# A change to a kernel

A Trainium2 kernel in Tile. Each change is traced through the code before it is run; then its result is given, and at the end why.

## The inputs

From the reference program:

~~~python
D_MODEL = 1024
BATCH = 1
SEQ = 512
DEPTH = 2
N_MIXERS = 2
EPS = 1e-6
NEG_INF = -1e30
HG_HEADS = 8
HG_DK = 128
HG_DV = D_MODEL // HG_HEADS
HG_CHUNK = 64
NSA_HEADS = 16
NSA_KV = 4
NSA_GROUP = NSA_HEADS // NSA_KV
NSA_HD = D_MODEL // NSA_HEADS
CMP_LEN = 32
CMP_STRIDE = 16
SEL_LEN = 64
SEL_TOPK = 16
WINDOW = 512
Q_BLOCK = 32
FORCED_SCORE = 1e4
D_FF = 2816
CONV_W = 3
DEPTH_2 = 1
FFN_RES_WEIGHT = 0.5
CONV_DIM = D_MODEL
CONV_K = 3
GLA_HEADS = 4
GLA_DK = D_MODEL // 2 // GLA_HEADS
GLA_DV = D_MODEL // GLA_HEADS
GLA_QK = GLA_HEADS * GLA_DK
GLA_V = GLA_HEADS * GLA_DV
GATE_RANK = 16
GATE_TAU = 16.0
CHUNK = 64
IN_SIZES = (CONV_DIM, CONV_DIM, CONV_DIM, GLA_QK, GLA_QK, GLA_V, GATE_RANK, GLA_V, D_MODEL, D_MODEL)
IN_COLS = sum(IN_SIZES)
SPLIT_POINTS = tuple(int(s) for s in np.cumsum(IN_SIZES)[:-1])
_drawn_inputs = setup_inputs
def setup_inputs(seed=0):
    out = dict(first_inputs(seed))
    for name, value in second_inputs(seed + 1).items():
        if name != "x":
            out[name + "_2"] = value
    return out
def setup_inputs(seed=0):
    import zlib
    import numpy as np
    out = dict(_drawn_inputs(seed))
    spreads = {}
    factors = {'norm_mix': 4.277,
     'norm_ffn': 4.864,
     'hg_gnorm': 8.0,
     'nsa_cmp_pe': 4.323,
     'ffn_conv_b': 7.454,
     'norm_ffn1_g_2': 5.104,
     'norm_mix_g_2': 2.9,
     'gate_b_2': 4.664,
     'gla_norm_g_2': 96.659,
     'norm_ffn2_g_2': 36.008,
     'final_norm_g_2': 20.286}
    for name, (base, spread) in spreads.items():
        noise = np.random.default_rng([zlib.crc32(name.encode()), seed]).standard_normal(out[name].shape)
        drawn = base * np.exp(spread * noise) if base else spread * noise
        out[name] = __import__('jax').numpy.asarray(drawn.astype(out[name].dtype))
    for name, factor in factors.items():
        out[name] = (out[name] * factor).astype(out[name].dtype)
    return out
~~~

## The kernel

This version passes the check below. Parts that the changes do not touch are left out, as marked.

~~~python
import heapq
from contextlib import ExitStack
import numpy as np
import concourse.bacc as bacc
import concourse.bass as bass
import concourse.tile as tile
from concourse import mybir
from concourse.bass_utils import run_bass_kernel_spmd
from concourse.masks import make_identity
F32 = mybir.dt.float32
F32R = mybir.dt.float32r
I32 = mybir.dt.int32
AF = mybir.ActivationFunctionType
OP = mybir.AluOpType
# ... lines 15 to 17 left out
KT = 8
DFF = 2816
FT = 22
EPS = 1e-6
# ... lines 22 to 27 stand in the diff
        self.done = False
class Weave:
    def __init__(self):
# ... lines 31 to 34 left out
    def spawn(self, gen, delay=0.0):
        task = Task(gen)
        self.n += 1
        heapq.heappush(self.q, (self.t + delay, self.n, task))
        return task
# ... lines 40 to 54 left out
    def wait(self, task):
        assert not self.busy
        while not task.done:
            self.t = max(self.t, self.q[0][0])
            self._step()
    def wait_in(self, task):
        while not task.done:
            yield 0.5
class Builder:
    def __init__(self, tc, I, out, ctx):
        self.tc = tc
        self.nc = tc.nc
        self.I = I
        self.out = out
        self.wv = Weave()
        self.sb = ctx.enter_context(tc.tile_pool(name="sb", bufs=1))
# ... lines 71 to 76 stand in the diff
    def big(self, tag, dt=F32):
        return self.t([128, 8, 512], tag, 1, dt)
    def w2(self, dt=F32):
        return self.t([128, 512], "w2", W2_BUFS, dt)
    def pg(self, shape=None):
        self.nm += 1
        return self.ps.tile(shape or [128, 512], F32, name=f"pg_{self.nm}", tag="g", bufs=4)
    def pa(self, i, shape=None):
        self.nm += 1
        return self.ps.tile(shape or [128, 512], F32, name=f"pa{i}_{self.nm}", tag=f"a{i}", bufs=1)
# ... lines 87 to 94 left out
    def w_dma(self):
# ... lines 96 to 99 left out
        ap, r0, nk, c0, ncol = self.wb[i]
        raw = self.t([128, nk, ncol], "raw", RAW_BUFS)
        src = ap[r0 * 128:(r0 + nk) * 128, c0:c0 + ncol].rearrange("(k p) m -> p k m", p=128)
        self.nc.sync.dma_start(raw, src)
        self.w_raw[i] = raw
    def w_split(self, i, slow=True):
# ... lines 106 to 108 left out
        while i != self.w_split_i:
            yield 0.3
        _, _, nk, _, ncol = self.wb[i]
        raw = self.w_raw.pop(i)
# ... lines 113 to 125 stand in the diff
        self.w_dma()
        self.w_dma()
        for i in range(HL_BUFS):
            self.w_task[i] = self.wv.spawn(self.w_split(i))
    def w_get(self, want):
        i = self.w_use_i
        assert self.wb[i][1:] == want[1:] and str(self.wb[i][0]) == str(want[0]), (self.wb[i], want)
        self.w_use_i += 1
        self.wv.wait(self.w_task.pop(i))
        return self.w_hl.pop(i)
# ... lines 136 to 150 left out
        mm(o, wh, xh, start=first, stop=False)
        mm(o, wh, xl, start=False, stop=False)
        mm(o, wl, xh, start=False, stop=last)
    def fm(self, X, jobs, halves=False, kint=False, waits=()):
        xh, xl = X
        got = [(self.w_get(b), b, ev) for b, ev in jobs]
        parts = HALVES if halves else FULL
        for i, (lo, hi) in enumerate(parts):
            n = hi - lo
            if halves and i < len(waits):
                self.wv.wait(waits[i])
            for (h, l), b, ev in got:
                nk, ncol = b[2], b[4]
                mts = [(m, min(128, ncol - m * 128)) for m in range((ncol + 127) // 128)]
                groups = [mts] if kint else [[m] for m in mts]
                for grp in groups:
                    pss = [self.pg() for _ in grp]
                    for k in range(nk):
                        for (m, mw), p in zip(grp, pss):
                            c = slice(m * 128, m * 128 + mw)
                            self.mm3(p[:mw, :n], h[:, k, c], l[:, k, c], xh[:, k, lo:hi], xl[:, k, lo:hi],
                                     k == 0, k == nk - 1)
                            self.wv.pe(3 * n * 0.000424)
                    for (m, mw), p in zip(grp, pss):
                        ev(m, p, lo, hi)
                if i == len(parts) - 1:
                    self.w_done()
    def tm(self, X, jobs, halves=False, waits=()):
        xh, xl = X
        got = [(self.w_get(b), b, ev) for b, ev in jobs]
        order = [(j, t) for j in range(len(got)) for t in range(4)]
        if halves:
            order.sort(key=lambda a: (a[1] // 2, a[0]))
        for i, (j, t) in enumerate(order):
            if halves and i % (2 * len(got)) == 0 and i // (2 * len(got)) < len(waits):
                self.wv.wait(waits[i // (2 * len(got))])
            (h, l), b, ev = got[j]
            nk, n = b[2], b[4]
            p = self.pg()
            for k in range(nk):
                tk = slice(t * 128, t * 128 + 128)
                mm = self.nc.tensor.matmul
                mm(p[:, :n], xh[:, k, tk], h[:, k, :], start=k == 0, stop=False)
                mm(p[:, :n], xh[:, k, tk], l[:, k, :], start=False, stop=False)
                mm(p[:, :n], xl[:, k, tk], h[:, k, :], start=False, stop=k == nk - 1)
                self.wv.pe(3 * n * 0.000424)
            ev(t, p)
            if t == 3:
                self.w_done()
    def split(self, h, l, src, engine="act"):
        if engine == "act":
            self.nc.scalar.activation(h, src, AF.Copy)
        else:
            self.nc.vector.tensor_copy(h, src)
        self.nc.vector.tensor_tensor(l, src, h.bitcast(F32), op=OP.subtract)
    def norm_new(self, double=None):
        self.n_acc = self.w2()
        self.n_sq7 = self.w2()
        self.n_double = double
# ... lines 210 to 228 left out
    def norm_sum(self, lo, hi, ps, acc, sq7):
        mm = self.nc.tensor.matmul
        for j in range(lo // 128, hi // 128):
            c = slice(j * 128, j * 128 + 128)
            mm(ps[:, c], acc[:, c], self.ones, start=True, stop=False)
            mm(ps[:, c], sq7[:, c], self.ones, start=False, stop=True)
            self.wv.pe(0.43)
    def rstd(self, ps, lo, hi):
# ... lines 237 to 239 left out
        sums = ps.rearrange("p (j m) -> p j m", m=128)[:, a:b, 0]
        nc.scalar.activation(r[:, a:b], sums, AF.Sqrt, bias=self.eps, scale=1.0 / D)
        nc.vector.reciprocal(r[:, a:b], r[:, a:b])
        return r
    def bcast(self, ps, r, lo, hi):
        for j in range(lo // 128, hi // 128):
# ... lines 246 to 268 stand in the diff
            self.norm_sum(lo, hi, ps2, self.n_acc2, self.n_sq72)
        r = self.rstd(ps, lo, hi)
        if self.n_double is not None:
            a, b = lo // 128, hi // 128
            r2, t = self.t([128, 4], "rstd", 6), self.t([128, 4], "rstd", 6)
            nc.vector.tensor_tensor(t[:, a:b], r[:, a:b], r[:, a:b], op=OP.mult)
            nc.vector.tensor_tensor(t[:, a:b], t[:, a:b], ps2.rearrange("p (j m) -> p j m", m=128)[:, a:b, 0],
                                    op=OP.mult)
# ... lines 277 to 301 stand in the diff
        make_identity(nc, self.ident)
        self.ones = self.t([128, 128], "ones")
# ... lines 304 to 306 left out
    def params(self):
        I, nc = self.I, self.nc
        flat = lambda ap: ap.rearrange("a b -> (a b)") if len(ap.shape) == 2 else (
            ap.rearrange("a b c -> (a b c)") if len(ap.shape) == 3 else ap)
        groups = [
            [("c", 8), ("norm_mix", 16), ("hg_lb", 16), ("hg_gnorm", 1), ("norm_ffn", 16), ("final_norm", 8)],
# ... lines 313 to 321 left out
        for gi, g in enumerate(groups):
            n = sum(m for _, m in g)
            st = self.t([128, 128], "pst", 1)
# ... lines 325 to 338 left out
    def P(self, name, off=0, n=8):
        c = self.pcol[name] + off
        return self.PT[:, c:c + n]
# ... lines 342 to 366 left out
    def ada_mac(self, acc, w, k, first):
# ... lines 368 to 370 left out
        else:
            nc.vector.scalar_tensor_tensor(acc, w, self.cact[:, k:k + 1], acc, op0=OP.mult, op1=OP.add)
    def ada_first_load(self):
        self.ada0 = []
        src = self.I["ada_w"][0].rearrange("(k p) m -> p k m", p=128)
        for i, j in enumerate((2, 3, 0, 1)):
            w = self.big(f"b{i}")
            for k in (0, 4):
                self.nc.sync.dma_start(w[:, k:k + 4], src[:, k:k + 4, j * 512:j * 512 + 512])
            self.ada0.append((j, w))
    def ada_first(self):
        self.mod = self.t([128, 96], "mod")
        for i, (j, w) in enumerate(self.ada0):
            acc = self.w2()
# ... lines 385 to 391 stand in the diff
        def load():
            if todo:
                j, k = todo.pop(0)
                w = self.w2()
                self.nc.scalar.dma_start(w, src[:, k, j * 512:j * 512 + 512])
                tiles.append(w)
        load()
        load()
        yield 6.0
        for j in js:
            acc = self.w2()
            for k in range(KT):
# ... lines 404 to 410 stand in the diff
        c = layer * 48 + which * 8
        return self.mod[:, c:c + 8]
    def gs(self, name, layer, which):
        t = self.t([128, 8], "gs", 3)
        self.nc.vector.scalar_tensor_tensor(t, self.m(layer, which), 1.0, self.P(name, layer * 8),
                                            op0=OP.add, op1=OP.mult)
        return t
    def resid(self, first_mt, scale, norm):
        nc = self.nc
        def ev(m, p, lo, hi):
            mt = first_mt + m
            x = self.x[:, mt, lo:hi]
            sc = scale if isinstance(scale, float) else scale[:, mt:mt + 1]
            if scale == 1.0 and isinstance(scale, float):
                nc.vector.tensor_tensor(x, p[:, :hi - lo], x, op=OP.add)
            else:
                nc.vector.scalar_tensor_tensor(x, p[:, :hi - lo], sc, x, op0=OP.mult, op1=OP.add)
            if norm:
                self.norm_add(mt, lo, hi)
        return ev
    def out_proj(self, X, blocks, scale, norm=True, after_half=None, kint_first=True, nhalf=2):
        nb = len(blocks)
        nf = nb - nhalf if norm else nb
        for i in range(nf):
            self.fm(X, [(blocks[i], self.resid(i * 2, scale, norm))], kint=kint_first and i == 0)
        if not norm:
            return
        jobs = [(blocks[i], self.resid(i * 2, scale, norm)) for i in range(nf, nb)]
        b, base = jobs[-1]
        def ev(m, p, lo, hi):
            base(m, p, lo, hi)
            if m == 1:
# ... lines 443 to 460 stand in the diff
        self.hg_mask = {}
        masks = self.t([128, 8, 128], "hmask", 1, I32)
        for m in (0, 1, 2, 4, 8, 16, 32, 64):
# ... lines 464 to 466 left out
            else:
# ... lines 468 to 471 left out
                nc.gpsimd.affine_select(v[:, :, 1, :], v[:, :, 1, :], pattern=[[-2 * m, nb], [0, m]],
                                        compare_op=OP.is_ge, fill=0.0, base=0, channel_multiplier=1)
                nc.gpsimd.affine_select(v[:, :, 1, :], v[:, :, 1, :], pattern=[[2 * m, nb], [0, m]],
                                        compare_op=OP.is_ge, fill=0.0, base=m - 1, channel_multiplier=-1)
                src = f
# ... lines 477 to 483 stand in the diff
        for a in range(2):
            base = par * 6 + a * 3
            sl = lambda i: B[i // 8][:, i % 8, :]
            st.append(dict(h=pair * 2 + a, q=sl(base), k=sl(base + 1), f=sl(base + 2),
                           g=sl(12 + a * 2), sc=sl(13 + a * 2)))
        ch = lambda ap: ap.rearrange("p (c t) -> p c t", t=128)
        def scores(s, a, m):
            p = self.pa(a, [128, 4, 128])
# ... lines 492 to 496 left out
        for a, s in enumerate(st):
            nc.gpsimd.memset(s["sc"], 0.0)
        for a, s in enumerate(st):
            scores(s, a, 0)
        for a, s in enumerate(st):
# ... lines 502 to 504 left out
        yield 1.2
        m = 1
# ... lines 507 to 513 stand in the diff
                qv = s["q"].rearrange("p (b h m) -> p b h m", h=2, m=m)
                kv = s["k"].rearrange("p (b h m) -> p b h m", h=2, m=m)
# ... lines 516 to 518 left out
                                        T[:, :, 1:2].to_broadcast([128, nb, m]), op=OP.mult)
                T2 = s["g"][:, s["off"]:s["off"] + nb]
# ... lines 521 to 528 stand in the diff
            for c in range(3):
                nc.tensor.transpose(pt[:, c * 128:c * 128 + 128], s["k"][:, c * 128:c * 128 + 128], self.ident)
                self.wv.pe(0.11)
            kt = s["f"]
            nc.scalar.activation(kt[:, :384], pt[:, :384], AF.Copy)
            yield 0.5
            pk = self.pa(2)
            for c in range(3):
                mm(pk[:, c * 128:c * 128 + 128], kt[:, c * 128:c * 128 + 128], v[:, c, h * 128:h * 128 + 128],
                   start=True, stop=True)
                self.wv.pe(0.22)
            S_ = self.w2().rearrange("p (c d) -> p c d", d=128)
            nc.vector.tensor_copy(S_[:, 0], pk[:, 0:128])
            for c in (1, 2):
                nc.vector.scalar_tensor_tensor(S_[:, c], S_[:, c - 1], s["T"][:, c:c + 1],
                                               pk[:, c * 128:c * 128 + 128], op0=OP.mult, op1=OP.add)
            yield 0.8
            po = self.pa(3)
            for c in range(4):
                cc = slice(c * 128, c * 128 + 128)
                mm(po[:, cc], v[:, c, h * 128:h * 128 + 128], s["sc"][:, cc], start=True, stop=c == 0)
                self.wv.pe(0.22)
# ... lines 551 to 557 stand in the diff
            pr = self.pa(2)
            for j in range(4):
# ... lines 560 to 563 left out
        yield 0.5
        for a, s in enumerate(st):
            r = s["r"]
            nc.scalar.activation(r, r, AF.Sqrt, bias=self.eps, scale=1.0 / 128)
            nc.vector.reciprocal(r, r)
        yield 0.8
        for a, s in enumerate(st):
# ... lines 571 to 578 stand in the diff
        blk = lambda c: (w, 0, 8, c, 256)
        v = self.t([128, 4, 1024], "b0")
        o = self.big("b1")
        B = [self.big("b2"), self.big("b3")]
        def ev_v(i):
# ... lines 584 to 634 stand in the diff
        out = []
        for a, b in self.ROUNDS:
            for t in range(a, b, 2):
                out += [(up, 0, 8, t * 128, 256), (up, 0, 8, DFF + t * 128, 256)]
            out += [(down, a, b - a, i * 256, 256) for i in range(4)]
        return out
    def ffn(self, X, waits, up, down, scale, after, conv=None):
        nc = self.nc
# ... lines 643 to 648 stand in the diff
                edge = {}
                def ev_a(m, p, lo, hi):
                    n = hi - lo
                    f = t + m
                    if (m, 0) not in act:
                        act[m, 0] = self.w2()
                        if conv is not None:
                            act[m, 1] = self.w2()
                    s_ = act[m, 0]
                    if conv is None:
                        nc.scalar.activation(s_[:, lo:hi], p[:, :n], AF.Silu)
# ... lines 660 to 662 left out
                    nc.scalar.activation(c[:, lo:hi], p[:, :n], AF.Identity, scale=w(2), bias=cb[:, f:f + 1])
                    for j, d in ((1, 1), (0, 2)):
                        nc.vector.scalar_tensor_tensor(c[:, lo + d:hi], p[:, :n - d], w(j), c[:, lo + d:hi],
                                                       op0=OP.mult, op1=OP.add)
                    if lo:
                        e = edge[m]
                        nc.vector.scalar_tensor_tensor(c[:, lo:lo + 2], e, w(0), c[:, lo:lo + 2],
                                                       op0=OP.mult, op1=OP.add)
                        nc.vector.scalar_tensor_tensor(c[:, lo:lo + 1], e[:, 1:2], w(1), c[:, lo:lo + 1],
                                                       op0=OP.mult, op1=OP.add)
# ... lines 673 to 675 left out
                    nc.scalar.activation(s_[:, lo:hi], c[:, lo:hi], AF.Silu)
                def ev_v(m, p, lo, hi):
                    s_ = act[m, 0]
                    f = t - a + m
                    nc.vector.tensor_tensor(s_[:, lo:hi], s_[:, lo:hi], p[:, :hi - lo], op=OP.mult)
# ... lines 681 to 689 stand in the diff
    def nsa_tables(self):
        nc = self.nc
        self.E = self.w2()
        nc.gpsimd.iota(self.E, pattern=[[-1, 512]], base=384, channel_multiplier=1,
                       allow_small_or_imprecise_dtypes=True)
        nc.gpsimd.affine_select(self.E, self.E, pattern=[[-1, 512]], compare_op=OP.is_ge, fill=1e33,
                                base=384, channel_multiplier=1)
        self.Ec = self.t([128, 4, 32], "Ec")
        nc.gpsimd.iota(self.Ec, pattern=[[128, 4], [-16, 32]], base=0, channel_multiplier=1,
                       allow_small_or_imprecise_dtypes=True)
        nc.vector.tensor_scalar(self.Ec, self.Ec, -15.5, None, op0=OP.add)
        nc.gpsimd.affine_select(self.Ec, self.Ec, pattern=[[128, 4], [-16, 32]], compare_op=OP.is_ge,
                                fill=1e33, base=-31, channel_multiplier=1)
# ... lines 703 to 708 left out
        nc.gpsimd.affine_select(self.tm0, self.tm0, pattern=[[0, 1]], compare_op=OP.is_ge, fill=0.0,
                                base=-31, channel_multiplier=1)
        self.zero = self.t([128, 1], "zero")
        nc.vector.memset(self.zero, 0.0)
        I = self.I
        self.cw1, self.cw2, self.cpe = [], [], []
        small = self.w2()
        for c in range(2):
# ... lines 717 to 722 left out
            w2 = small[:64, c * 128:c * 128 + 64]
# ... lines 724 to 728 left out
            pt = self.t([128, 32], f"cpe_{c}")
# ... lines 730 to 766 left out
    def nsa(self, X, waits):
        nc, mm, wv = self.nc, self.nc.tensor.matmul, self.wv
        w = self.I["nsa_w_in"][0]
        blk = lambda c: (w, 0, 8, c, 48 if c == 2560 else 256)
# ... lines 771 to 778 left out
        def ev_v(br):
            def ev(t, p):
                pv = p[:, :256].rearrange("p (g d) -> p g d", g=4)
                nc.scalar.activation(V[:, br, t, :, 0:64], pv, AF.Copy)
                nc.vector.tensor_tensor(V[:, br, t, :, 64:128], pv, V[:, br, t, :, 0:64].bitcast(F32),
                                        op=OP.subtract)
            return ev
        def ev_gate(m, p, lo, hi):
            gf = self.w2()
            nc.scalar.activation(gf[:48], p[:48], AF.Sigmoid)
            pt = self.pa(0)
# ... lines 790 to 795 left out
        def ev_c(c):
            def ev(m, p, lo, hi):
                pv = p.rearrange("p (n l) -> p n l", l=16)
                for e in range(2):
                    r = slice(e * 64, e * 64 + 64)
                    g = m * 2 + e
                    uv = U[:, c, g].rearrange("p (n l) -> p n l", l=16)
                    pe = self.cpe[c][r]
                    nc.vector.tensor_tensor(uv[0:64], pv[r], pe[:, None, 0:16].to_broadcast([64, 32, 16]), op=OP.add)
                    nc.vector.tensor_tensor(uv[64:128, 0:31], pv[r, 1:32],
                                            pe[:, None, 16:32].to_broadcast([64, 31, 16]), op=OP.add)
            return ev
        def ev_k(br):
            def ev(m, p, lo, hi):
                e0, e1 = m * 2, m * 2 + 1
                tmp = self.w2(F32R)
                nc.scalar.activation(K[0:64, br, e0], p[0:64], AF.Copy)
                nc.vector.tensor_tensor(K[64:128, br, e0], p[0:64], K[0:64, br, e0].bitcast(F32), op=OP.subtract)
                nc.scalar.activation(tmp[64:128], p[64:128], AF.Copy)
                nc.vector.tensor_tensor(K[64:128, br, e1], p[64:128], tmp[64:128].bitcast(F32), op=OP.subtract)
                nc.vector.tensor_copy(K[0:64, br, e1], tmp[64:128])
            return ev
        def ev_q(i):
            def ev(m, p, lo, hi):
                nc.scalar.activation(Q[:, i * 2 + m, :], p, AF.Copy, scale=-0.125)
            return ev
        nc.gpsimd.memset(U[64:128, :, :, 496:512], 0.0)
        self.tm(X, [(blk(1792), ev_v(0)), (blk(2304), ev_v(1))], halves=True, waits=waits)
        self.fm(X, [(blk(2560), ev_gate)])
        self.fm(X, [(blk(1024), ev_c(0))])
        self.fm(X, [(blk(1280), ev_c(1))])
        comp = wv.spawn(self.nsa_compress(U, kcp, vcr), 1.5)
        self.fm(X, [(blk(1536), ev_k(0))])
        self.fm(X, [(blk(2048), ev_k(1))])
        for i in range(4):
            self.w_hold = i == 3
# ... lines 832 to 837 stand in the diff
        b3 = self.big("b3", F32R)
        PTB = [[b3[:, (b * 2 + i) * 2:(b * 2 + i) * 2 + 2, :].rearrange("p a (j t) -> p (a j) t", j=2)
# ... lines 840 to 845 left out
        def pack(h):
# ... lines 847 to 851 left out
            nc.scalar.activation(A[r], src, AF.Copy)
# ... lines 853 to 857 left out
        def cmp_scores(g):
            st = scr[1][:, 1280:1792]
# ... lines 860 to 892 left out
        def cmp_fin(g, z):
# ... lines 894 to 897 left out
            ph, pl = self.w2(F32R), self.w2(F32R)
# ... lines 899 to 905 left out
        NT, P_, po = {}, {}, {}
        def qk(u):
# ... lines 908 to 915 left out
            pa = []
# ... lines 917 to 946 left out
        def tr(u):
            pa = P_.pop(u)
# ... lines 949 to 975 left out
        def pv(u):
# ... lines 977 to 988 left out
            if br == 1:
                ph, pl = cmpP[g]
# ... lines 991 to 1001 left out
        st = cmp_scores(0)
# ... lines 1003 to 1006 left out
        pend = {}
# ... lines 1008 to 1023 left out
        oh, ol = self.big("hTh", F32R), self.big("hTl", F32R)
# ... lines 1025 to 1029 left out
        I = self.I
# ... lines 1031 to 1044 left out
        self.wg = [(I["w_out_gla_2"][0], 0, 8, i * 256, 256) for i in range(4)]
        self.wo = [(I["w_o_2"][0], 0, 8, i * 256, 256) for i in range(4)]
# ... lines 1047 to 1070 left out
    def gla_core(self, h, q, k, glr, v, o):
        nc, mm, wv = self.nc, self.nc.tensor.matmul, self.wv
# ... lines 1073 to 1078 left out
        nc.scalar.activation(z, p, AF.Identity, bias=self.P("gate_b_2", h, 1))
        nc.scalar.activation(e, z, AF.Abs)
        nc.scalar.activation(e, e, AF.Exp, scale=-1.0)
        nc.scalar.activation(e, e, AF.Ln, bias=self.one)
# ... lines 1083 to 1090 left out
        nc.scalar.activation(E2, E2, AF.Exp, scale=-1.0)
# ... lines 1092 to 1122 left out
        pt = self.pa(0)
# ... lines 1124 to 1130 left out
        for c in range(3):
            if c == 0:
                pk = self.pa(1)
            elif c == 2:
                pk = self.pa(0)
# ... lines 1136 to 1144 left out
        for dv in range(2):
            po = self.pa(2 + dv)
# ... lines 1147 to 1167 left out
        pb = self.pa(0)
# ... lines 1169 to 1174 left out
    def hybrid(self, X, waits, after):
        nc, mm, wv = self.nc, self.nc.tensor.matmul, self.wv
        H = self.HY
        w = self.I["w_in_2"][0]
        blk = lambda c, n=256: (w, 0, 8, c, n)
# ... lines 1180 to 1183 left out
        def ev_v(i):
            def ev(t, p):
                nc.scalar.activation(v[:, t, i * 256:i * 256 + 256], p[:, :256], AF.Copy)
            return ev
        self.tm(X, [(blk(H["v"] + i * 256), ev_v(i)) for i in range(2)], halves=True, waits=waits)
        for i in (2, 3):
            self.tm(X, [(blk(H["v"] + i * 256), ev_v(i))])
        glr = self.w2()
        def ev_lr(m, p, lo, hi):
            nc.scalar.activation(glr[:16], p[:16], AF.Copy)
        self.fm(X, [(blk(H["lr"], 16), ev_lr)])
        def ev_cp(slot, sc):
            def ev(m, p, lo, hi):
                nc.scalar.activation(qk[:, slot + m, :], p, AF.Copy, scale=sc)
            return ev
        for i in range(2):
            self.fm(X, [(blk(H["q"] + i * 256), ev_cp(i * 2, 128 ** -0.5))])
            self.fm(X, [(blk(H["k"] + i * 256), ev_cp(4 + i * 2, 1.0))])
# ... lines 1202 to 1207 stand in the diff
                nc.scalar.activation(R[:, i * 2 + m, :], p, AF.Silu)
            return ev
        for i in range(4):
            self.fm(X, [(blk(H["r"] + i * 256), ev_r(i))])
        wv.wait(core)
# ... lines 1213 to 1218 stand in the diff
            u = {}
            def ev_cc(m, p, lo, hi):
                u[m] = self.w2()
                nc.scalar.activation(u[m], p, AF.Copy)
            def ev_cu(m, p, lo, hi):
                f = i * 2 + m
                nc.vector.tensor_tensor(u[m], u[m], p, op=OP.mult)
                y = self.w2()
                nc.scalar.activation(y, u[m], AF.Copy, scale=cw(2, f))
                for j, d in ((1, 1), (0, 2)):
                    nc.vector.scalar_tensor_tensor(y[:, d:], u[m][:, :S - d], cw(j, f), y[:, d:],
                                                   op0=OP.mult, op1=OP.add)
                u[m] = y
            def ev_cb(m, p, lo, hi):
                f = i * 2 + m
                nc.vector.tensor_tensor(u[m], u[m], p, op=OP.mult)
# ... lines 1235 to 1240 stand in the diff
                nc.scalar.activation(M1[:, i * 2 + m, :], p, AF.Sigmoid)
            def ev_c(m, p, lo, hi):
                f = i * 2 + m
# ... lines 1244 to 1249 stand in the diff
                nc.scalar.activation(SB[:, i * 2 + m, :], p, AF.Sigmoid)
            self.fm(X, [(blk(H["gb"] + i * 256), ev_gb)])
        gh, gl = self.big("hTh", F32R), self.big("hTl", F32R)
# ... lines 1253 to 1258 stand in the diff
                t = self.w2()
                nc.vector.tensor_tensor(t, SB[:, f, :], p, op=OP.mult)
# ... lines 1261 to 1266 stand in the diff
        g = self.P("final_norm_g_2")
        ps = self.pa(0)
        yield 0.9
        self.norm_sum(lo, hi, ps, self.n_acc, self.n_sq7)
        r = self.rstd(ps, lo, hi)
        yield 0.5
        dst = self.out[0].rearrange("(j p) d -> p j d", p=128)
        for k in range(KT):
            x = self.x[:, k, lo:hi]
            nc.vector.tensor_scalar(x, x, g[:, k:k + 1], None, op0=OP.mult)
        for j in range(lo // 128, hi // 128):
            for i in range(2):
                p = self.pa(1 + i, [128, 4, 128])
# ... lines 1280 to 1282 left out
                nc.scalar.activation(ot[:, j, i * 512:i * 512 + 512], p.rearrange("p k t -> p (k t)"), AF.Copy,
                                     scale=r[:, j:j + 1])
            nc.sync.dma_start(dst[:, j, :], ot[:, j, :])
            yield 0.3
    def blocks(self):
# ... lines 1288 to 1296 stand in the diff
        out += self.ffn_blocks(I["ffn_w_up"][0], I["ffn_w_down"][0])
        w = I["nsa_w_in"][0]
# ... lines 1299 to 1306 left out
    def conv_ffn(self, X, waits, layer, after):
        I = self.I
        cw = self.P("ffn_conv_w", layer * 66, 66)
        cb = self.P("ffn_conv_b", layer * 22, 22)
        self.ffn(X, waits, I["ffn_w_up"][layer], I["ffn_w_down"][layer], self.m(layer, 5), after, (cw, cb))
# ... lines 1312 to 1319 left out
    def x_in(self, xt):
        nc = self.nc
        for k in range(KT):
# ... lines 1323 to 1327 left out
    def dump(self):
        nc = self.nc
        ot = self.t([128, 4, 1024], "hTl")
        for k in range(KT):
            p = self.pg([128, 4, 128])
            for j in range(4):
                nc.tensor.transpose(p[:, j, :], self.x[:, k, j * 128:j * 128 + 128], self.ident)
            nc.vector.tensor_copy(ot[:, :, k * 128:k * 128 + 128], p)
# ... lines 1336 to 1341 stand in the diff
        self.w_init(self.blocks())
        self.w_start()
        self.x_in(xt)
# ... lines 1345 to 1360 stand in the diff
        def begin1():
            wv.wait(t1)
# ... lines 1363 to 1370 stand in the diff
            return self.dump()
        I = self.I
        def begin2():
            gg = self.t([128, 8], "gs", 3)
# ... lines 1375 to 1381 stand in the diff
            return self.dump()
        begin, st = self.norm_to(self.P("norm_mix_g_2"))
# ... lines 1384 to 1395 stand in the diff
            def after(lo, hi):
                tasks.append(wv.spawn(self.final_half(lo, hi, ot)))
            return after
        self.ffn(st2["X"], st2["tasks"], I["ffn2_w_gu_2"][0], I["ffn2_w_down_2"][0], 0.5, begin_out)
        for t in tasks:
            wv.wait(t)
def build(tc, I, out, stop=99):
# ... lines 1403 to 1407 left out
    I = {}
    feed = {}
    for n, a in arrays.items():
        I[n] = nc.dram_tensor(f"in_{n}_dram", a.shape, mybir.dt.from_np(a.dtype), kind="ExternalInput").ap()
# ... lines 1412 to 1417 left out
~~~

## The check

Each version is built for the chip and then run in the instruction-level simulator with its race detector on. The run must end, and the outputs must be finite and agree with the reference within bounds. A version can fail by a data race, a semaphore race, a deadlock, NaN or inf, wrong values, a read of memory that it has not written, or a refusal by the build. The simulator fills memory that was never written with NaN and refuses most reads of bytes that still belong to an earlier tile. Tile gives a tile its slot at its first write; tiles of one tag take their slots in the order in which the code first writes them, while other ready work may be reordered; a deadlock over slots is found when the kernel is built.

## Change 1, to the kernel above

~~~diff
--- before.py
+++ after.py
@@ -22,6 +22,9 @@
 HALVES = ((0, 256), (256, 512))
 FULL = ((0, 512),)
 RAW_BUFS, HL_BUFS, W2_BUFS = 2, 3, 10
+HG_D1, HG_D2 = 0.8, 2.0
+NORM_D1, NORM_D2, NORM_STEP = 1.6, 1.0, 0.5
+MARKS = None
 class Task:
     def __init__(self, gen):
         self.gen = gen
@@ -71,6 +74,10 @@
         self.ps = ctx.enter_context(tc.tile_pool(name="ps", bufs=1, space=bass.MemoryType.PSUM))
         ctx.enter_context(tc.manual_schedule())
         self.nm = 0
+    def mark(self, name):
+        if MARKS is not None:
+            n = self.nc.get_next_instruction_name()
+            MARKS.append((int("".join(c for c in str(n) if c.isdigit())), name))
     def t(self, shape, tag, bufs=1, dt=F32):
         self.nm += 1
         return self.sb.tile(shape, dt, name=f"{tag}_{self.nm}", tag=tag, bufs=bufs)
@@ -113,13 +120,13 @@
         h = self.t([128, nk, ncol], "wh", HL_BUFS, F32R)
         l = self.t([128, nk, ncol], "wl", HL_BUFS, F32R)
         self.w_hl[i] = (h, l)
-        step = max(1, 1024 // ncol)
+        step = max(1, 512 // ncol)
         for k in range(0, nk, step):
             e = min(nk, k + step)
             nc.scalar.activation(h[:, k:e], raw[:, k:e], AF.Copy)
             nc.vector.tensor_tensor(l[:, k:e], raw[:, k:e], h[:, k:e].bitcast(F32), op=OP.subtract)
             if slow:
-                yield 2.0
+                yield 1.4
         self.w_split_i += 1
         self.w_dma()
     def w_start(self):
@@ -246,23 +253,35 @@
             self.nc.tensor.matmul(ps[:, j * 128:j * 128 + 128], r[:, j:j + 1].to_broadcast([128, 128]),
                                   self.ident, start=True, stop=True)
             self.wv.pe(0.22)
-    def norm_out(self, X, k, lo, hi, ps, gs, sh):
-        nc = self.nc
-        t1 = self.w2()
-        xh, xl = X[0][:, k, lo:hi], X[1][:, k, lo:hi]
-        nc.vector.scalar_tensor_tensor(t1[:, lo:hi], self.x[:, k, lo:hi], gs[:, k:k + 1], ps[:, lo:hi],
-                                       op0=OP.mult, op1=OP.mult)
-        if sh is None:
-            nc.scalar.activation(xh, t1[:, lo:hi], AF.Copy)
-            nc.vector.tensor_tensor(xl, t1[:, lo:hi], xh.bitcast(F32), op=OP.subtract)
-        else:
-            nc.scalar.activation(xh, t1[:, lo:hi], AF.Identity, bias=sh[:, k:k + 1])
-            nc.vector.scalar_tensor_tensor(xl, t1[:, lo:hi], sh[:, k:k + 1], xh.bitcast(F32),
-                                           op0=OP.add, op1=OP.subtract)
-    def norm_half(self, X, lo, hi, gs, sh=None):
-        nc = self.nc
+    def norm_outs(self, X, lo, hi, steps):
+        nc = self.nc
+        pend = None
+        for k in range(KT + 1):
+            if k < KT:
+                gs, ps, sh = steps(k)
+                t1 = self.w2()
+                xh = X[0][:, k, lo:hi]
+                nc.vector.scalar_tensor_tensor(t1[:, lo:hi], self.x[:, k, lo:hi], gs[:, k:k + 1], ps[:, lo:hi],
+                                               op0=OP.mult, op1=OP.mult)
+                if sh is None:
+                    nc.scalar.activation(xh, t1[:, lo:hi], AF.Copy)
+                else:
+                    nc.scalar.activation(xh, t1[:, lo:hi], AF.Identity, bias=sh[:, k:k + 1])
+            if pend is not None:
+                pk, pt, psh = pend
+                xl, ph = X[1][:, pk, lo:hi], X[0][:, pk, lo:hi].bitcast(F32)
+                if psh is None:
+                    nc.vector.tensor_tensor(xl, pt[:, lo:hi], ph, op=OP.subtract)
+                else:
+                    nc.vector.scalar_tensor_tensor(xl, pt[:, lo:hi], psh[:, pk:pk + 1], ph,
+                                                   op0=OP.add, op1=OP.subtract)
+                yield NORM_STEP
+            if k < KT:
+                pend = (k, t1, sh)
+    def norm_half(self, X, lo, hi, gs, sh=None, prev=None):
+        nc = self.nc
+        yield NORM_D1
         ps = self.pa(0)
-        yield 0.9
         self.norm_sum(lo, hi, ps, self.n_acc, self.n_sq7)
         if self.n_double is not None:
             ps2 = self.pa(1)
@@ -277,25 +296,25 @@
             nc.scalar.activation(t[:, a:b], t[:, a:b], AF.Sqrt, bias=self.eps, scale=1.0 / D)
             nc.vector.reciprocal(t[:, a:b], t[:, a:b])
             nc.vector.tensor_tensor(r2[:, a:b], t[:, a:b], r[:, a:b], op=OP.mult)
-        yield 0.8
-        pb = self.pa(0)
+        yield NORM_D2
+        if prev is not None:
+            yield from self.wv.wait_in(prev)
+        pb = self.pa(2)
         if self.n_double is None:
             self.bcast(pb, r, lo, hi)
         else:
-            pb2 = self.pa(1)
+            pb2 = self.pa(3)
             self.bcast(pb2, r2, lo, hi)
             self.bcast(pb, r, lo, hi)
-        for k in range(KT):
-            if self.n_double is None:
-                self.norm_out(X, k, lo, hi, pb, gs, sh)
-            else:
+        double = self.n_double
+        yield from self.norm_outs(X, lo, hi, lambda k: (gs, pb if double is None else pb2, sh))
+        if double is not None:
+            for k in range(KT):
                 x = self.x[:, k, lo:hi]
-                self.norm_out(X, k, lo, hi, pb2, gs, sh)
-                nc.vector.scalar_tensor_tensor(x, x, self.n_double[:, k:k + 1], pb[:, lo:hi],
-                                               op0=OP.mult, op1=OP.mult)
-        yield 0.0
-    def norm_tiles(self):
-        return self.big("hTh", F32R), self.big("hTl", F32R)
+                nc.vector.scalar_tensor_tensor(x, x, double[:, k:k + 1], pb[:, lo:hi], op0=OP.mult, op1=OP.mult)
+                yield NORM_STEP
+    def norm_tiles(self, tags):
+        return self.big(tags[0], F32R), self.big(tags[1], F32R)
     def consts(self):
         nc = self.nc
         self.ident = self.t([128, 128], "ident")
@@ -385,7 +404,7 @@
             for k in range(KT):
                 self.ada_mac(acc, w[:, k, :], k, k == 0)
             self.ada_cols(0, j, acc, i % 2)
-    def ada_rest(self, layer, js, pai):
+    def ada_rest(self, layer, js, pai, pace):
         src = self.I["ada_w"][layer].rearrange("(k p) m -> p k m", p=128)
         todo = [(j, k) for j in js for k in range(KT)]
         tiles = []
@@ -404,7 +423,7 @@
                 w = tiles.pop(0)
                 self.ada_mac(acc, w, k, k == 0)
                 load()
-                yield 1.0
+                yield pace
             self.ada_cols(layer, j, acc, pai)
             yield 0.5
     def m(self, layer, which, k=None):
@@ -443,18 +462,19 @@
                 after_half(lo, hi)
         jobs[-1] = (b, ev)
         self.fm(X, jobs, halves=True)
-    def norm_to(self, gs, sh=None, double=None):
+    def norm_to(self, gs, sh=None, double=None, tags=("hTh", "hTl")):
         st = {}
         def begin():
             self.norm_new(double)
-            st["X"], after, st["tasks"] = self.next_norm(gs, sh)
+            st["X"], after, st["tasks"] = self.next_norm(gs, sh, tags)
             return after
         return begin, st
-    def next_norm(self, gs, sh=None):
-        X = self.norm_tiles()
+    def next_norm(self, gs, sh=None, tags=("hTh", "hTl")):
+        X = self.norm_tiles(tags)
         tasks = []
         def after(lo, hi):
-            tasks.append(self.wv.spawn(self.norm_half(X, lo, hi, gs, sh)))
+            prev = tasks[-1] if tasks else None
+            tasks.append(self.wv.spawn(self.norm_half(X, lo, hi, gs, sh, prev)))
         return X, after, tasks
     def hg_masks(self):
         nc = self.nc
@@ -477,7 +497,7 @@
             mi = masks[:, len(self.hg_mask), :]
             nc.vector.tensor_copy(mi, src)
             self.hg_mask[m] = mi[:, None, :].to_broadcast([128, 4, 128])
-    def hg_core(self, pair, v, o, B, done):
+    def hg_core(self, pair, v, o, B, done, gated, gain):
         nc, mm = self.nc, self.nc.tensor.matmul
         par = pair % 2
         st = []
@@ -507,7 +527,7 @@
         while m < 128:
             for a, s in enumerate(st):
                 scores(s, a, m)
-            yield 0.6
+            yield HG_D1
             for a, s in enumerate(st):
                 nb = 512 // (2 * m)
                 T = s["T"].rearrange("p (b h) -> p b h", h=2)
@@ -521,8 +541,10 @@
                 s["off"] += nb
                 nc.vector.tensor_tensor(T2, T[:, :, 0], T[:, :, 1], op=OP.mult)
                 s["T"] = T2
-            yield 1.6
+            yield HG_D2
             m *= 2
+        while not self.hg_v:
+            yield 0.5
         for a, s in enumerate(st):
             h = s["h"]
             pt = self.pa(a)
@@ -551,7 +573,7 @@
                 if c:
                     mm(po[:, cc], S_[:, c - 1], s["q"][:, cc], start=False, stop=True)
                     self.wv.pe(0.22)
-            nc.scalar.activation(o[:, h, :], po, AF.Copy)
+            nc.scalar.activation(s["g"], po, AF.Copy)
             sq = s["k"]
             nc.scalar.activation(sq, po, AF.Square)
             yield 1.4
@@ -571,8 +593,12 @@
             h = s["h"]
             pb = self.pa(a)
             self.bcast(pb, s["r"], 0, 512)
-            nc.vector.tensor_tensor(o[:, h, :], o[:, h, :], pb, op=OP.mult)
-        done[pair] = True
+            if h in gated:
+                nc.vector.tensor_tensor(s["g"], s["g"], pb, op=OP.mult)
+                nc.vector.scalar_tensor_tensor(o[:, h, :], o[:, h, :], gain, s["g"], op0=OP.mult, op1=OP.mult)
+            else:
+                nc.vector.tensor_tensor(o[:, h, :], s["g"], pb, op=OP.mult)
+                done.add(h)
     def hgrn(self, X, waits):
         nc = self.nc
         w = self.I["hg_w_in"][0]
@@ -584,51 +610,61 @@
             def ev(t, p):
                 nc.scalar.activation(v[:, t, i * 256:i * 256 + 256], p[:, :256], AF.Copy)
             return ev
-        self.tm(X, [(blk(2048), ev_v(0)), (blk(2304), ev_v(1))], halves=True, waits=waits)
-        for i in (2, 3):
-            self.tm(X, [(blk(2048 + i * 256), ev_v(i))])
-        done = {}
+        done, gated = set(), set()
+        gain = self.P("hg_gnorm", 0, 1)
         tasks = []
         sl = lambda i: B[i // 8][:, i % 8, :]
-        for pair in range(4):
+        def pair_qf(pair, first=False):
             if pair >= 2:
                 self.wv.wait(tasks[pair - 2])
             base = (pair % 2) * 6
             def ev_q(m, p, lo, hi):
-                nc.scalar.activation(sl(base + m * 3), p, AF.Copy)
+                nc.scalar.activation(sl(base + m * 3)[:, lo:hi], p[:, :hi - lo], AF.Copy)
             def ev_f(m, p, lo, hi):
                 h = pair * 2 + m
-                f, k = sl(base + m * 3 + 2), sl(base + m * 3 + 1)
-                nc.scalar.activation(f, p, AF.Sigmoid)
-                nc.scalar.activation(k, p, AF.Sigmoid, scale=-1.0)
+                f, k = sl(base + m * 3 + 2)[:, lo:hi], sl(base + m * 3 + 1)[:, lo:hi]
+                nc.scalar.activation(f, p[:, :hi - lo], AF.Sigmoid)
+                nc.scalar.activation(k, p[:, :hi - lo], AF.Sigmoid, scale=-1.0)
                 nc.vector.tensor_scalar(f, f, self.lb1[:, h:h + 1], self.lb[:, h:h + 1], op0=OP.mult, op1=OP.add)
                 nc.vector.tensor_scalar(k, k, self.lb1[:, h:h + 1], None, op0=OP.mult)
-            self.fm(X, [(blk(pair * 256), ev_q)])
-            self.fm(X, [(blk(1024 + pair * 256), ev_f)])
+            self.fm(X, [(blk(pair * 256), ev_q), (blk(1024 + pair * 256), ev_f)], halves=first, kint=first,
+                    waits=waits)
             prev = tasks[-1] if tasks else None
-            def core(pair=pair, prev=prev):
+            def core():
                 if prev is not None:
                     yield from self.wv.wait_in(prev)
-                yield from self.hg_core(pair, v, o, B, done)
+                yield from self.hg_core(pair, v, o, B, done, gated, gain)
             tasks.append(self.wv.spawn(core(), 1.0))
-        gain = self.P("hg_gnorm", 0, 1)
-        sg = {}
+        self.hg_v = False
+        pair_qf(0, True)
+        pair_qf(1)
+        self.mark('  hg-v')
         for i in range(4):
-            if i == 1:
-                for t in tasks:
-                    self.wv.wait(t)
-            def ev_g(m, p, lo, hi):
-                s_ = self.w2()
-                nc.scalar.activation(s_, p, AF.Silu)
-                sg[i * 2 + m] = s_
-            self.fm(X, [(blk(3072 + i * 256), ev_g)])
-            if i == 1:
-                oh, ol = self.big("b2", F32R), self.big("b3", F32R)
-            if i >= 1:
-                for h in sorted(sg):
-                    oo = o[:, h, :]
-                    nc.vector.scalar_tensor_tensor(oo, oo, gain, sg.pop(h), op0=OP.mult, op1=OP.mult)
-                    self.split(oh[:, h, :], ol[:, h, :], oo)
+            self.tm(X, [(blk(2048 + i * 256), ev_v(i))])
+        self.hg_v = True
+        self.mark('  hg-qf2')
+        pair_qf(2)
+        pair_qf(3)
+        self.mark('  hg-g')
+        def ev_g(i):
+            def ev(m, p, lo, hi):
+                h = i * 2 + m
+                if h in done:
+                    s_ = self.w2()
+                    nc.scalar.activation(s_, p, AF.Silu)
+                    nc.vector.scalar_tensor_tensor(o[:, h, :], o[:, h, :], gain, s_, op0=OP.mult, op1=OP.mult)
+                else:
+                    gated.add(h)
+                    nc.scalar.activation(o[:, h, :], p, AF.Silu)
+            return ev
+        for i in range(4):
+            self.fm(X, [(blk(3072 + i * 256), ev_g(i))])
+        self.mark('  hg-tail')
+        for t in tasks:
+            self.wv.wait(t)
+        oh, ol = self.big("hTh", F32R), self.big("hTl", F32R)
+        for h in range(8):
+            self.split(oh[:, h, :], ol[:, h, :], o[:, h, :])
         return oh, ol
     ROUNDS = ((0, 6), (6, 14), (14, 22))
     def ffn_blocks(self, up, down):
@@ -643,6 +679,7 @@
         if conv is not None:
             cw, cb = conv
         for r, (a, b) in enumerate(self.ROUNDS):
+            self.mark('  up%d' % r)
             mh, ml = self.big("b0", F32R), self.big("b1", F32R)
             for t in range(a, b, 2):
                 act = {}
@@ -681,9 +718,10 @@
                     self.split(mh[:, f, lo:hi], ml[:, f, lo:hi], s_[:, lo:hi])
                 first = r == 0 and t == a
                 self.fm(X, [((up, 0, 8, t * 128, 256), ev_a), ((up, 0, 8, DFF + t * 128, 256), ev_v)],
-                        halves=first, waits=waits)
+                        halves=first, kint=first, waits=waits)
             if r == len(self.ROUNDS) - 1:
                 after = after()
+            self.mark('  dn%d' % r)
             self.out_proj((mh, ml), [(down, a, b - a, i * 256, 256) for i in range(4)], scale,
                           norm=r == len(self.ROUNDS) - 1, after_half=after)
     NSA_COLS = (1792, 2304, 2560, 1024, 1280, 1536, 2048, 0, 256, 512, 768)
@@ -832,6 +870,7 @@
             self.fm(X, [(blk(i * 256), ev_q(i))])
         wv.wait(comp)
         scr = [self.t([128, 2048], tag, HL_BUFS) for tag in ("wh", "wl")]
+        self.mark('nsa-att')
         ring = [self.big("hTh", F32R), self.big("hTl", F32R)]
         slot = lambda i: ring[i // 8][:, i % 8, :]
         PTA = [[slot(12 + b * 2 + i).rearrange("p (j t) -> p j t", j=2) for i in range(2)] for b in range(2)]
@@ -1202,6 +1241,7 @@
         def cores():
             for h in range(4):
                 yield from self.gla_core(h, qk[:, h, :], qk[:, 4 + h, :], glr, v, o)
+        self.mark('hy-r')
         core = wv.spawn(cores(), 1.0)
         def ev_r(i):
             def ev(m, p, lo, hi):
@@ -1213,6 +1253,7 @@
         G = o
         for k in range(KT):
             nc.gpsimd.tensor_tensor(G[:, k, :], G[:, k, :], R[:, k, :], op=OP.mult)
+        self.mark('hy-conv')
         ch, cl = self.big("b0", F32R), self.big("b2", F32R)
         cw = lambda j, f: self.P("conv_w_2", j * 8 + f, 1)
         for i in range(4):
@@ -1235,6 +1276,7 @@
                 self.split(ch[:, f, :], cl[:, f, :], u[m])
             for n, ev in (("cc", ev_cc), ("cu", ev_cu), ("cb", ev_cb)):
                 self.fm(X, [(blk(H[n] + i * 256), ev)])
+        self.mark('hy-ga')
         M1 = self.big("b3")
         for i in range(4):
             def ev_ga(m, p, lo, hi):
@@ -1244,6 +1286,7 @@
                 nc.vector.tensor_tensor(M1[:, f, :], M1[:, f, :], p, op=OP.mult)
             self.fm(X, [(blk(H["ga"] + i * 256), ev_ga)])
             self.fm((ch, cl), [(self.wc[i], ev_c)])
+        self.mark('hy-gb')
         SB = self.big("b0")
         for i in range(4):
             def ev_gb(m, p, lo, hi):
@@ -1253,6 +1296,7 @@
         for k in range(KT):
             self.split(gh[:, k, :], gl[:, k, :], G[:, k, :])
         mh, ml = self.big("b1", F32R), self.big("b2", F32R)
+        self.mark('hy-wg')
         for i in range(4):
             def ev_g(m, p, lo, hi):
                 f = i * 2 + m
@@ -1261,6 +1305,7 @@
                 nc.vector.tensor_tensor(t, t, M1[:, f, :], op=OP.add)
                 self.split(mh[:, f, :], ml[:, f, :], t)
             self.fm((gh, gl), [(self.wg[i], ev_g)], kint=i == 0)
+        self.mark('hy-wo')
         self.out_proj((mh, ml), self.wo, 1.0, after_half=after())
     def final_half(self, lo, hi, ot):
         nc = self.nc
@@ -1288,9 +1333,8 @@
         I = self.I
         out = []
         w = I["hg_w_in"][0]
-        out += [(w, 0, 8, 2048 + i * 256, 256) for i in range(4)]
-        for i in range(4):
-            out += [(w, 0, 8, i * 256, 256), (w, 0, 8, 1024 + i * 256, 256)]
+        qf = lambda i: [(w, 0, 8, i * 256, 256), (w, 0, 8, 1024 + i * 256, 256)]
+        out += qf(0) + qf(1) + [(w, 0, 8, 2048 + i * 256, 256) for i in range(4)] + qf(2) + qf(3)
         out += [(w, 0, 8, 3072 + i * 256, 256) for i in range(4)]
         self.hg_out = [(I["hg_w_out"][0], 0, 8, i * 256, 256) for i in range(4)]
         out += self.hg_out
@@ -1336,6 +1380,7 @@
         nc.sync.dma_start(self.out[0].rearrange("(j p) d -> p j d", p=128), ot)
     def build(self, stop=99):
         nc, wv = self.nc, self.wv
+        self.mark('pro')
         self.consts()
         xt = self.load_x()
         self.ada_first_load()
@@ -1345,16 +1390,19 @@
         self.params()
         self.ada_first()
         self.hg_masks()
-        wv.spawn(self.ada_rest(0, (4, 5, 6, 7, 8, 9, 10, 11), 3))
+        wv.spawn(self.ada_rest(0, (4, 5, 6, 7, 8, 9, 10, 11), 3, 3.0))
         X, after, tasks = self.next_norm(self.gs("norm_mix", 0, 1), self.m(0, 0))
         for lo, hi in HALVES:
             after(lo, hi)
+        self.mark('hg')
         oX = self.hgrn(X, tasks)
-        begin, st = self.norm_to(self.gs("norm_ffn", 0, 4), self.m(0, 3))
+        self.mark('hgout')
+        begin, st = self.norm_to(self.gs("norm_ffn", 0, 4), self.m(0, 3), tags=("b2", "b3"))
         self.out_proj(oX, self.hg_out, self.m(0, 2), after_half=begin())
         if stop == 1:
             return self.dump()
-        t1 = wv.spawn(self.ada_rest(1, range(12), 3))
+        self.mark('ffn0')
+        t1 = wv.spawn(self.ada_rest(1, range(12), 3, 2.7))
         if stop == 2:
             self.conv_ffn(st["X"], st["tasks"], 0, lambda: (self.norm_new(), lambda lo, hi: None)[1])
             return self.dump()
@@ -1363,8 +1411,10 @@
             b1, self.st1 = self.norm_to(self.gs("norm_mix", 1, 1), self.m(1, 0))
             return b1()
         self.conv_ffn(st["X"], st["tasks"], 0, begin1)
+        self.mark('nsa')
         self.nsa_tables()
         oX = self.nsa(self.st1["X"], self.st1["tasks"])
+        self.mark('nsa-out')
         begin, st = self.norm_to(self.gs("norm_ffn", 1, 4), self.m(1, 3))
         self.out_proj(oX, self.nsa_out, self.m(1, 2), after_half=begin())
         if stop == 3:
@@ -1375,7 +1425,9 @@
             nc.vector.tensor_tensor(gg, self.P("final_norm"), self.P("norm_ffn1_g_2"), op=OP.mult)
             b2, self.st2 = self.norm_to(gg, double=self.P("final_norm"))
             return b2()
+        self.mark('ffn1')
         self.conv_ffn(st["X"], st["tasks"], 1, begin2)
+        self.mark('sw1')
         if stop == 4:
             for t in self.st2["tasks"]:
                 wv.wait(t)
@@ -1384,12 +1436,14 @@
         self.ffn(self.st2["X"], self.st2["tasks"], I["ffn1_w_gu_2"][0], I["ffn1_w_down_2"][0], 0.5, begin)
         if stop == 5:
             return self.dump()
+        self.mark('hy')
         self.gla_consts()
         begin, st2 = self.norm_to(self.P("norm_ffn2_g_2"))
         self.hybrid(st["X"], st["tasks"], begin)
         if stop == 6:
             return self.dump()
         tasks = []
+        self.mark('sw2')
         def begin_out():
             self.norm_new()
             ot = self.t([128, 4, 1024], "hTh")
~~~

### Trace

1. Hunks in order.
- Constants and a `mark` that does nothing while `MARKS = None`.
- `w_split` uses chunks of `512 // ncol` and yields 1.4.
- `norm_out` becomes the generator `norm_outs`. `norm_half` gains `prev`, new delays, and broadcasts in `pa(2)`/`pa(3)` instead of `pa(0)`/`pa(1)`.
- `ada_rest` gets `pace` (3.0 and 2.7, formerly 1.0).
- `norm_to`/`next_norm` take `tags`.
- `hg_core` puts its result in `s["g"]` and uses `done`/`gated` sets.
- `hgrn` reorders its projections, uses halves, and puts `oh, ol` in `hTh`/`hTl`.
- `ffn`'s first `fm` gets `kint`. `blocks` is reordered. The layer-0 FFN input moves to `b2`/`b3`.

2. `w_split`: for `ncol` 256 and `nk` 8, step is 2 and k runs 0, 2, 4, 6. For `ncol` 48, step is 10 and one trip covers 0:8; for 16, step 32 does the same. With `nk` 6, k is 0, 2, 4. Every k-slice of `h` and `l` is still written once.

3. `norm_outs` by hand.
- k=0: `t1` and `xh[0]` are emitted, nothing is pending, then `pend = (0, t1, sh)`.
- k=1: a new `t1` and `xh[1]`, then `xl[0]` from `pt`, the old tile, and `psh[:, 0:1]`.
- k=7: emits `xh[7]` and `xl[6]`. k=8: only `xl[7]`.

All eight pairs are written before the task is done. Two `w2` tiles are open at a time. The first op has one PSUM input, `ps`, beside the SBUF `x`, which is legal: the Trainium skill's PSUM page allows VectorE one PSUM tensor input.

4. Can a one-buffer PSUM tag block now that `pb` stays open across yields? Half 1 runs `yield from self.wv.wait_in(prev)` before `pb = self.pa(2)`, so its first write follows half 0's last read in code order. `ps` in `pa(0)` and `ps2` in `pa(1)` are read by `rstd` and the `t` multiplication with no yield between, so they close within one step. The adaLN task uses `pa(3)`, while a single norm holds only `pa(2)`. A double norm holds `pa(3)` too, but arises only in `begin2`, after `begin1` ran `wv.wait(t1)`. `hg_core` uses `pa(2)`, but core 0 is spawned after `pair_qf(0, True)` waited on both halves. `nsa_tables` and `gla_consts` run before the next waits, and any `pa` use of theirs is left out; that remains open.

5. The double norm now updates `x` after all outputs. `norm_outs` reads the old `x` for all k, then the loop scales `x` using `pb`. The task ends only afterwards, and the consumer waits on it per half before its `resid` can touch `x`. The `rstd` tag has 6 slots, and two halves need r, r2, t each, exactly 6.

6. Weight order. `blocks` gives q0, f0, q1, f1, v×4, q2, f2, q3, f3, g×4. `hgrn` calls `pair_qf(0)`, `pair_qf(1)`, four `tm`, `pair_qf(2)`, `pair_qf(3)`, four g. Within `pair_qf` the jobs are q then f. The assertion in `w_get` holds. Two blocks are held out of `HL_BUFS` 3.

7. `pair_qf(0, True)`: for part 0, `wait(waits[0])`, one group of two `pg` tiles per job, n=256. `ev_q` writes `sl(...)[:, 0:256]`; part 1 writes 256:512. `ev_f` slices both destinations and `p` alike. Pairs 1 to 3 run with FULL, after both waits were met. Closures take `pair` and `base` from the call, so there is no late binding. In `ffn`, `kint` runs `ev_a` for m=0, 1 and then `ev_v`, the old order of events.

8. Who writes `v` before core 0 reads it? `while not self.hg_v` holds the core until the four `tm` calls are emitted. `self.hg_v = False` precedes the first spawn. Does main then wait on a stalled core? `pair_qf(2)` waits on task 0 only after `self.hg_v = True`. The stalled core has no printed PSUM tile open at that yield.

9. `s["g"]` as the output: it also holds the running products, `T2 = s["g"][:, s["off"]:...]`. Their last printed readers are the `S_` operations with `s["T"][:, c:c + 1]`, emitted before `activation(s["g"], po, ...)`. Tile orders that overwrite after them. The next pair reuses `g` only after `wait_in(prev)`. Where `s["r"]` lives is in left-out lines; no printed line puts it in `g`.

10. Gate order, both ways. If the core ends first, it writes `o[:, h, :] = g * pb` and `done.add(h)`, and `ev_g` later multiplies by gain and the Silu tile. If `ev_g` comes first, `gated.add(h)`, `o` holds Silu, and the core multiplies by gain and the normalised `s["g"]`. Each test and its write share one step. The product is the same.

11. Tile tags. `oh, ol` in `hTh`/`hTl` are first written after the last X reader, the fourth g `fm`. `b2`/`b3` for the FFN input are written after all cores were waited on. `ffn` then takes `b0`, `b1`, whose `v` and `o` readers are already emitted. `begin1` returns to `hTh`/`hTl`, released after `hg_out`. The NSA tile in `b3` comes after the last up-projection.

12. Does the slower adaLN leave `mod` unwritten when `gs("norm_ffn", 0, 4)` reads columns 32 to 39? Those come from j=8, 9, the fifth and sixth of the list: 6 + 5·24.5 + 24 = 152.5 us, perhaps 168 with late resumes. `hgrn` spends 16 blocks × 10.4 us = 166 us on projections plus about 8 us of first norm. The cores are serial, each with 7 × 2.8 us of yields, core 0 waiting for `v` near 85 us. That alone puts the tail near 190 us before core PE time is added. The read follows the write. `m(0, 5)`, from j=10, 11, is needed only at the first down-projection.

13. `w2`, 10 slots, at the FFN start: adaLN 3, `t1` 2, `act` 4 make 9. `n_acc` and `n_sq7` would make 11, but half 1's sums come 1.6 us after its spawn, while the first `ev_a` comes after 16 × 0.326 = 5.2 us of PE. An overlap of both adaLN tasks would need the first, about 202 us and up, to last past `hg_out`, 42 us after step 12's tail. That does not follow from these times.

14. Weighing: no certain fault is found. What remains is possible only: hidden PSUM use in `nsa_tables`/`gla_consts` meeting an open `pa(2)`, the place of `s["r"]`, and time margins in the weave. The riskiest new access is the `mod` read after slower adaLN, closed by the `wv.wait(t)` loop over the cores that stands before `gs`. The forecast is a pass.

Verdict before the run: it passes the check (chance of passing: 77 in 100).

### Result

The version passed the check.

## Why change 1 passed

A near version deadlocked:

~~~text
DeadlockException: Deadlock detected!
Tile pa0_79_370 (needed by I-371, InstMatmult from kernel.py::253) is waiting for a slot of tag 'a0' of pool 'ps' (bufs=1); all of that tag's slots are held by pa0_76_360.
Tile raw_100_449 (needed by I-450, InstDMACopy from kernel.py::110) is waiting for a slot of tag 'raw' of pool 'sb' (bufs=2); all of that tag's slots are held by raw_13_91, raw_83_384.
If the tiles on a line above must be live at the same time, raise bufs= for their tag or give some of them another tag.
  line 1461, in kernel: with tile.TileContext(nc) as tc:
~~~

From that version to this one:

~~~diff
--- before.py
+++ after.py
@@ -279,8 +279,8 @@
             if k < KT:
                 pend = (k, t1, sh)
-    def norm_half(self, X, lo, hi, gs, sh=None):
-        nc = self.nc
+    def norm_half(self, X, lo, hi, gs, sh=None, prev=None):
+        nc = self.nc
+        yield NORM_D1
         ps = self.pa(0)
-        yield NORM_D1
         self.norm_sum(lo, hi, ps, self.n_acc, self.n_sq7)
         if self.n_double is not None:
@@ -298,9 +298,11 @@
             nc.vector.tensor_tensor(r2[:, a:b], t[:, a:b], r[:, a:b], op=OP.mult)
         yield NORM_D2
-        pb = self.pa(0)
+        if prev is not None:
+            yield from self.wv.wait_in(prev)
+        pb = self.pa(2)
         if self.n_double is None:
             self.bcast(pb, r, lo, hi)
         else:
-            pb2 = self.pa(1)
+            pb2 = self.pa(3)
             self.bcast(pb2, r2, lo, hi)
             self.bcast(pb, r, lo, hi)
@@ -472,5 +474,6 @@
         tasks = []
         def after(lo, hi):
-            tasks.append(self.wv.spawn(self.norm_half(X, lo, hi, gs, sh)))
+            prev = tasks[-1] if tasks else None
+            tasks.append(self.wv.spawn(self.norm_half(X, lo, hi, gs, sh, prev)))
         return X, after, tasks
     def hg_masks(self):
@@ -541,4 +544,6 @@
             yield HG_D2
             m *= 2
+        while not self.hg_v:
+            yield 0.5
         for a, s in enumerate(st):
             h = s["h"]
@@ -631,4 +636,5 @@
                 yield from self.hg_core(pair, v, o, B, done, gated, gain)
             tasks.append(self.wv.spawn(core(), 1.0))
+        self.hg_v = False
         pair_qf(0, True)
         pair_qf(1)
@@ -636,4 +642,5 @@
         for i in range(4):
             self.tm(X, [(blk(2048 + i * 256), ev_v(i))])
+        self.hg_v = True
         self.mark('  hg-qf2')
         pair_qf(2)
~~~

The risk is a one-buffer PSUM tile staying open across yields. `norm_outs` now yields `NORM_STEP` between reads of `pb`, so the other half's task can emit code in between.

The near version took `pb = self.pa(0)` in both halves with no wait. Its message shows the result. `pa0_79_370` is needed by I-371, a matmul from `kernel.py::253`, the line in `bcast`, so it is a broadcast tile. It waits for tag `a0`, held by `pa0_76_360`, the first half's `pb`: its two broadcast matmuls and the first two trips of `norm_outs`, with their two `w2` tiles, fill the numbers 361 to 369 exactly. That slot frees only after reads written later in the code, behind the second half's work. The `raw` line is likely a consequence: the splits that would free the two `raw` tiles stand behind the same block.

In this version `yield from self.wv.wait_in(prev)` stands before `pb = self.pa(2)`, so the second broadcast is emitted after the first half's last read. Moving `pb` off `pa(0)` also lets the second half's `ps`, which is summed before that wait, take `a0` while the first `pb` is open. `ps` itself is summed and read by `rstd` without a printed yield.

The rule comes from the text of the check and the message: slots go at first write, in code order, with bufs=1. The `hg_v` lines guard something else, reading `v` before its projections; this message does not show that failure (not run).

On a chip. No chip run of this version is shown, and a pass in the simulator leaves that open.

The trace in hindsight. Step 4 decided it: it named the open `pb`, the `wait_in(prev)` line and the separate tags, which is the near version's fault.

Step 14 is false in "closed by the `wv.wait(t)` loop over the cores": that loop waits on the `hg_core` tasks and not on `ada_rest`, whose handle from the layer-0 spawn is not kept. What orders the `mod` read is only the time margin of step 12, about 152.5 against an estimated 190.

Steps 4, 5, 9, 12 and 13 lean partly on left-out lines or on the weave's clock. The pass settles their doubts for this build: no slot cycle through `nsa_tables` or `gla_consts`, no early `mod` read and no `w2` cycle.

To carry over. When, under `tc.manual_schedule()`, a generator that holds a one-buffer PSUM tile gains yields between its reads, check that no other task can first-write the same tag before the last read, for instance by a wait before that write or by another tag.
